# A change to a kernel

A Trainium2 kernel in raw Bass. Each change is traced through the code before it is run; then its result is given, and at the end why.

## The inputs

From the reference program:

~~~python
D_MODEL = 1024
BATCH = 1
SEQ = 512
DEPTH = 2
N_MEM = 256
GROUP_WIDTH = 512
D_MIX = 4 * GROUP_WIDTH
NORM_EPS = 1e-6
RET_HEADS = 4
RET_HEAD_DIM = 128
RET_CHUNK = 128
ROPE_BASE = 10000.0
SSD_HEADS = 8
SSD_HEAD_DIM = 64
SSD_GROUPS = 2
SSD_STATE = 128
SSD_CONV = 4
SSD_CHUNK = 128
SSD_BC = SSD_GROUPS * SSD_STATE
SSD_CONV_DIM = GROUP_WIDTH + 2 * SSD_BC
SSD_NORM_GROUP = GROUP_WIDTH // SSD_GROUPS
DT_MIN = 1e-3
DT_MAX = 1e-1
A_INIT_MIN = 1.0
A_INIT_MAX = 16.0
SB_HEADS = 4
SB_HEAD_DIM = 128
SB_BLOCK = 128
MEM_HEADS = 4
MEM_HEAD_DIM = 128
IN_SIZES = (GROUP_WIDTH, GROUP_WIDTH, GROUP_WIDTH, GROUP_WIDTH,
            SSD_CONV_DIM, GROUP_WIDTH, SSD_HEADS,
            GROUP_WIDTH, GROUP_WIDTH, GROUP_WIDTH, GROUP_WIDTH,
            GROUP_WIDTH, GROUP_WIDTH)
D_IN = sum(IN_SIZES)
D_FF = 2816
D_POOL = 256
POOL_WINDOWS = (2, 4, 8, 16)
POOL_GROUP = D_POOL // len(POOL_WINDOWS)
D_CONV = 256
CONV_WIDTH = 3
NA_HEADS = 8
NA_HEAD_DIM = 64
GRID_W = 64
def setup_inputs(seed=0):
    out = dict(first_inputs(seed))
    for name, value in second_inputs(seed + 1).items():
        if name != "x":
            out[name + "_2"] = value
    return out
def setup_inputs(seed=0):
    import zlib
    import numpy as np
    out = dict(_drawn_inputs(seed))
    spreads = {}
    factors = {'d_skip': 4.763,
     'ssd_norm_g': 3.315,
     'mem_norm_g': 8.0,
     'pool_scale_2': 2.943,
     'rpb_2': 8.0}
    for name, (base, spread) in spreads.items():
        noise = np.random.default_rng([zlib.crc32(name.encode()), seed]).standard_normal(out[name].shape)
        drawn = base * np.exp(spread * noise) if base else spread * noise
        out[name] = jnp.asarray(drawn.astype(out[name].dtype))
    for name, factor in factors.items():
        out[name] = (out[name] * factor).astype(out[name].dtype)
    return out
~~~

## The kernel

This version passes the check below. Parts that the changes do not touch are left out, as marked.

~~~python
from contextlib import ExitStack
from itertools import chain
import numpy as np
import concourse.bass as bass
from concourse import mybir
F32 = mybir.dt.float32
F32R = mybir.dt.float32r
ALU = mybir.AluOpType
ACT = mybir.ActivationFunctionType
AX = mybir.AxisListType
P = 128
DEPTH = 2
# ... lines 13 to 40 left out
OUT2_CHUNKS = (0, 1, 4, 5, 2, 3, 6, 7)
NA_H = 8
NA_D = 64
GRID_W = 64
NA_R = 8
CONV2 = 256
LOG_G = np.log(1.0 - 2.0 ** (-5.0 - np.arange(HEADS, dtype=np.float32))).astype(np.float32)
RET_DECAY = [float(x) for x in np.exp(np.float32(P) * LOG_G)]
PER_LAYER = dict(
    b_bm=1, b_g=8, b_gc=8, b_raw=1, conv_silu=8, conv_tap=8, d_bc=4, d_e=4, d_in=4, d_kv=4, d_sc=4, d_skip=4,
# ... lines 51 to 57 stand in the diff
ROW1 = 3608
BELOW_RS = 28164
def constants():
    f = np.float32
    i = np.arange(P)
# ... lines 63 to 77 stand in the diff
        "intra": intra.reshape(P, -1), "xi": xi.reshape(P, -1), "zeta": zeta,
    }
    cl = i // NA_R
    def mask(qb, kb):
        c, k = 16 * qb + cl[:, None], 16 * kb + cl[None, :]
        lo = np.clip(c - 8, 0, GRID_W - 16)
        return np.where((k >= lo) & (k < lo + 16), 0, -NEG)
    masks = np.stack([mask(0, 0), mask(2, 1), mask(1, 1), mask(1, 2), mask(3, 3)], 1)
    assert (mask(0, 1) == mask(1, 2)).all() and (mask(3, 2) == mask(2, 1)).all() and (mask(2, 2) == mask(1, 1)).all()
    sel = np.zeros((P, NA_R, P))
    for k in range(NA_R):
        sel[k - i % NA_R + 7, k, i] = -1.0
    pool = np.zeros((P, 4, 4, 144))
    t = np.arange(SEQ)
    for g, w in enumerate((2, 4, 8, 16)):
        lo, hi = np.clip(t - w // 2, 0, SEQ), np.clip(t - w // 2 + w, 0, SEQ)
        m = ((t[:, None] >= lo[None]) & (t[:, None] < hi[None])) / (hi - lo)[None].astype(f) - np.eye(SEQ)
# ... lines 95 to 100 left out
    return {"ident": np.eye(P)}, first, second, {"sel": sel.reshape(P, -1)[:15]}
# ... lines 102 to 107 left out
def build(nc, x_in, mem_in, stream, const0, const1, const2, rows1, conv1, w_dt, ln_rows, pool_w, cols2, rpb, sel_in, out):
# ... lines 109 to 113 left out
    with ctx:
        def sb(name, shape, dt=F32, on=ctx):
            return on.enter_context(nc.sbuf_tensor(name, shape, dt))
        def sem(name):
            return ctx.enter_context(nc.semaphore(name))
# ... lines 119 to 136 left out
        fA = sb("fA", [P, 4, 512], on=one)
        fB = sb("fB", [P, 4, 512], on=one)
        tA = sb("tA", [P, 4, 512], on=one)
        tB = sb("tB", [P, 4, 512], on=one)
        mix = sb("mix", [P, 4, 512], on=one)
        y_acc = sb("y_acc", [P, TILES, D], on=one)
        with ExitStack() as over:
            xn = sb("xn", [P, 2, 1024], on=over)
        stick_c = sb("stick_c", [P, 4, P], F32R, on=one)
        sb("xn_rest", [P, 1536], on=one)
        state = sb("state", [P, 512], on=one)
        mk = tB[:, 0:2, :].rearrange("p c n -> p (c n)").rearrange("p (h n) -> p h n", h=4)
        mem_t = fA[:, :, :].rearrange("p c n -> p (c n)").rearrange("p (t d) -> p t d", t=2)
        with ExitStack() as over:
            sA = sb("sA", [P, 2048], on=over)
            sB = sb("sB", [P, 2048], on=over)
        mem_s = sA[:, :].rearrange("p (t d) -> p t d", t=2)
        junk = fB[:, 0:2, :].rearrange("p c n -> p (c n)")
        mixT_hi = sb("mixT_hi", [P, 4, SEQ], F32R, on=one)
# ... lines 156 to 193 left out
        def x_tile(t):
            return xn[:, t, :] if t < 2 else mem_t[:, t - 2, :]
# ... lines 196 to 208 left out
        def c1v(name):
            a, b = at1[name]
            return cst[:, a:b]
# ... lines 212 to 214 left out
        I = ident[:, 0:P]
        G = ctx.enter_context(nc.psum_tensor("G", [P, 4, 512], F32))
        A = ctx.enter_context(nc.psum_tensor("A", [P, 4, 512], F32))
        raw_in = [sem("raw_in0"), sem("raw_in1")]
        hi_done = sem("hi_done")
        lo_done = sem("lo_done")
        blk_used = sem("blk_used")
        g_done = [sem(f"g_done{i}") for i in range(3)]
        g_free = [sem(f"g_free{i}") for i in range(4)]
        const_in, x_loaded, out_done = sem("const_in"), sem("x_loaded"), sem("out_done")
        const1_in = sem("const1_in")
        const2_in = sem("const2_in")
        stage = {}
        def st(name):
# ... lines 229 to 242 stand in the diff
                  "b_g b_gc b_bm b_raw p_t p_tc p_y z_y y2h y2l n_s n_m n_p n_pn n_t n_tc n_o n_oh n_oo n_ol na_w").split():
            st(n)
        S = stage
        def so_far(l, name):
            return l * PER_LAYER[name]
        def bcast(ap, shape):
            return ap.to_broadcast(shape)
        block = ctx.enter_context(nc.Block())
        def perm_view(ap):
            return ap.rearrange("p (r c) -> p c r", c=GRID_W)
        @block.sync
        def _(sp):
            order = []
            for l in range(DEPTH):
                last = l + 1 == DEPTH
                keys, values = ([], []) if last else ([(l + 1) * BLOCK1 + i for i in READ1[0:2]],
                                                      [(l + 1) * BLOCK1 + i for i in READ1[2:4]])
                order += [l * BLOCK1 + i for i in READ1[4 if l else 0:36]] + keys
                order += [l * BLOCK1 + i for i in READ1[36:38]] + values
            order += range(DEPTH * BLOCK1, DEPTH * (BLOCK1 + BLOCK2))
            sp.dma_start(mem_t, mem_in.rearrange("a (t p) d -> p (a t) d", p=P)).then_inc(landed["mem0_in"], 16)
# ... lines 264 to 282 left out
        def _(pe):
            mm = nc.tensor.matmul
            pe.sem_inc(blk_used, 2)
            class Pos:
                pair, off, ubase, u = 0, 0, 0, 0
                turn = 0
            def gemm_steps(kbs, jobs, operand_ready=None, fine=False):
                c = 0
                for b, nk in enumerate(kbs):
# ... lines 292 to 295 left out
                    for n, (bank, emits) in enumerate(jobs):
                        if b == 0:
                            pe.wait_ge(g_free[bank], Pos.ubase + Pos.u + 1)
# ... lines 299 to 317 left out
            def results_read():
                for bank in range(4):
                    pe.wait_ge(g_free[bank], Pos.ubase + Pos.u + 1)
# ... lines 321 to 362 left out
            def advance(steps, n):
                for _ in range(n):
                    next(steps)
# ... lines 366 to 379 left out
            def gemm_token_halves(jobs, ready, turn_second):
# ... lines 381 to 385 left out
                for p in range(2):
                    for b in range(2):
# ... lines 388 to 391 left out
                        for n, (bank, emits) in enumerate(jobs[p]):
                            if bank not in met:
                                pe.wait_ge(g_free[bank], Pos.ubase + Pos.u + 1)
# ... lines 395 to 426 left out
            def memory_values():
                steps = gemm_steps((4, 4), [(o, [tok(o, xT_hi, xT_lo, 2 + o // 2, col=(o % 2) * 256, n=256)])
                                            for o in range(4)])
                advance(steps, 6)
                token_pair(x_tile, 0)
                advance(steps, 2)
                finished(steps)
            def gemm_last_half(kbs, order, hi, lo, between, third=False):
# ... lines 435 to 440 left out
                for i, (b, t, k0, k1) in enumerate(order):
# ... lines 442 to 445 left out
                    if b == 0:
                        pe.wait_ge(g_free[t], Pos.ubase + Pos.u + 1)
# ... lines 448 to 477 left out
            def mem_attention():
                results_read()
                fill = chain(feature_steps(), token_steps())
                for q in range(TILES):
                    if q:
                        pe.wait_ge(S["m_y"], so_far(l, "m_y") + q)
                    for h in range(HEADS):
                        last = mm(A[:, h // 2, (h % 2) * 256:(h % 2) * 256 + 256], fA[:, h, q * P:q * P + P],
                                  mk[:, h, :], start=True, stop=True)
                    last.then_inc(S["m_log"], 1)
                    advance(fill, 2)
                    pe.wait_ge(S["m_p"], so_far(l, "m_p") + 4 * (q + 1))
                    pm = sA[:, 0:1024]
# ... lines 491 to 493 left out
                    last.then_inc(S["m_pt"], 1)
                    advance(fill, 2)
                    pe.wait_ge(S["m_ptc"], so_far(l, "m_ptc") + q + 1)
                    for h in range(HEADS):
                        for k in range(2):
                            last = mm(A[:, 0, h * P:h * P + P], sB[:, (2 * h + k) * P:(2 * h + k + 1) * P],
                                      tA[:, k, h * P:h * P + P], start=(k == 0), stop=(k == 1))
                    last.then_inc(S["m_o"], 1)
                finished(fill)
            def retention():
# ... lines 504 to 515 stand in the diff
                for c in range(3):
                    for h in range(HEADS):
                        last = nc.tensor.transpose(A[:, c, h * P:h * P + P], fB[:, h, c * P:c * P + P], I)
                    last.then_inc(S["rz_t"], 1)
                advance(gate, 1)
                pe.wait_ge(S["rz_used"], so_far(l, "rz_used") + 3)
                for c in range(TILES):
                    for h in range(HEADS):
                        last = mm(A[:, 0, h * P:h * P + P], fB[:, h, c * P:c * P + P], fA[:, h, c * P:c * P + P],
                                  start=True, stop=True)
                    last.then_inc(S["r_s"], 1)
                    advance(gate, (2, 2, 1, 1)[c])
                    if c < 3:
                        if c:
                            pe.wait_ge(S["r_st"], so_far(l, "r_st") + 4 * c)
                        for h in range(HEADS):
                            last = mm(A[:, 2, h * P:h * P + P], sB[:, c * 512 + h * P:c * 512 + h * P + P],
                                      tA[:, c, h * P:h * P + P], start=True, stop=True)
                        last.then_inc(S["r_kv"], 1)
                    pe.wait_ge(S["r_sm"], so_far(l, "r_sm") + c + 1)
                    if c:
                        pe.wait_ge(S["r_yu"], so_far(l, "r_yu") + c)
                        pe.wait_ge(S["r_st"], so_far(l, "r_st") + 4 * c)
                    for h in range(HEADS):
                        last = mm(A[:, 1, h * P:h * P + P], xn[:, 0, h * P:h * P + P], tA[:, c, h * P:h * P + P],
                                  start=True, stop=(c == 0))
                        if c:
                            last = mm(A[:, 1, h * P:h * P + P], sA[:, h * 512 + c * P:h * 512 + c * P + P],
                                      state[:, h * P:h * P + P], start=False, stop=True)
                    last.then_inc(S["r_y"], 1)
                finished(gate)
            def stick():
                results_read()
                values, gate = token_steps(), token_steps(fine=True)
                flat = A[:, :, :].rearrange("p b n -> p (b n)")
                pe.wait_ge(S["s_const"], so_far(l, "s_const") + 4)
                for h in range(HEADS):
                    if h:
                        pe.wait_ge(S["s_w"], so_far(l, "s_w") + 2 * h)
                    for i in (1, 2, 3, 0):
                        n = (4 - i) * P
                        last = mm(flat[:, SB_AT[i]:SB_AT[i] + n], fB[:, h, i * P:i * P + P], fA[:, h, i * P:SEQ],
# ... lines 558 to 560 left out
                    advance(values, (5, 0, 0, 0)[h])
                    advance(gate, (0, 8, 8, 8)[h])
                    for i in (1, 2, 3, 0):
                        if i < 2:
                            pe.wait_ge(S["s_sp"], so_far(l, "s_sp") + 2 * h + 2 - i)
                        for k in range(i, 4):
                            w, n = (k - i) * P, (4 - k) * P
                            for part in (sp_hi(k), sp_lo(k)):
                                mm(flat[:, SB_AT[i] + w:SB_AT[i] + w + n], stick_c[:, 0 if k == i else 1, :], part,
                                   start=False, stop=False, skip_group_check=True)
                        last = mm(flat[:, SB_AT[i]:SB_AT[i] + P], stick_c[:, 2, :], stick_c[:, 3, :],
                                  start=False, stop=True, skip_group_check=True)
                        if i in (3, 0):
                            last.then_inc(S["s_cum"], 1)
                    advance(values, (3, 0, 0, 0)[h])
                    if h == 0:
                        finished(values)
                    advance(gate, (2, 2, 2, 2)[h])
# ... lines 579 to 583 left out
                    for j in range(4):
                        for i in range(j + 1):
                            last = mm(A[:, 3, j * P:j * P + P], sA[:, SB_AT[i] + (j - i) * P:SB_AT[i] + (j - i + 1) * P],
# ... lines 587 to 589 left out
            def ssd():
# ... lines 591 to 610 left out
                mm(A[:, 2, 32:64], c1v("minus_ones"), da, start=True, stop=True).then_inc(S["dt_cs"], 1)
# ... lines 612 to 697 left out
            def gain_columns():
                pe.wait_ge(landed["lnt_in"], 16)
# ... lines 700 to 741 left out
            def pool_mixer():
# ... lines 743 to 754 left out
                for ch in range(2):
                    pe.wait_ge(S["p_tc"], so_far(l, "p_tc") + ch + 1)
                    mm(A[:, 2 + ch, :], poolw[:, ch, :], y2tmp(ch), start=True, stop=True).then_inc(S["p_y"], 1)
# ... lines 758 to 841 left out
        def _(act):
            fn = nc.scalar.activation
            for i in range(4):
                act.sem_inc(g_free[i], 1)
            act.dma_start(ident[:, :], const0).then_inc(const_in, 16)
            class Pos:
                pair, off, end, ubase, u = 0, 0, 0, 0, 0
# ... lines 849 to 851 left out
            def link(ins):
                N.ch += 1
                ins.then_inc(S["act_chain"], 1)
                act.wait_ge(S["act_chain"], N.ch)
            def split(nk=KB, ahead=0):
                r, s = Pos.off % 2, (Pos.off + Pos.turn) % 2
                act.wait_ge(raw_in[r], (Pos.pair + Pos.off // 2 + 1) * 16)
                act.wait_ge(blk_used, 2 * Pos.pair + Pos.off + 1 - ahead)
                fn(w_hi[:, s, 0:nk, :], raw[:, r, 0:nk, :], ACT.Copy).then_inc(hi_done, 1)
                Pos.off += 1
# ... lines 862 to 867 left out
            def unit(evac, nxt, blocks=None):
                if nxt:
                    split(nxt[0])
                evac()
                for nk in nxt[1:]:
                    split(nk)
                Pos.u += 1
                Pos.end += blocks or len(nxt)
            def done(bank):
                if bank < 3:
                    act.wait_ge(g_done[bank], Pos.ubase + Pos.u + 1)
                else:
                    act.wait_ge(blk_used, 2 * Pos.pair + Pos.end + 2)
            def evac4(dst, func=ACT.Copy, src=None, scale=1.0):
                def go():
                    for b in range(4):
                        done(b)
                        fn(dst(b), src(b) if src else G[:, b, :], func, scale=scale).then_inc(g_free[b], 1)
                return go
# ... lines 887 to 965 left out
            def stick():
# ... lines 967 to 969 left out
                for h in range(HEADS):
                    if h == 3:
                        split()
                    for i, c in enumerate(parts):
# ... lines 974 to 976 left out
                        fn(sB[:, c], sB[:, c], ACT.Ln, bias=1.0).then_inc(S["s_ln"], 1)
                    if h == 0:
                        split()
                    for i, c in enumerate(parts):
                        act.wait_ge(S["s_cum"], so_far(l, "s_cum") + 2 * h + i + 1)
                        fn(sA[:, c], flat[:, c], ACT.Exp).then_inc(S["s_w"], 1)
# ... lines 983 to 989 left out
            def silu_conv(buf, base):
# ... lines 991 to 996 left out
                def silu(b):
                    act.wait_ge(g_free[b], Pos.ubase + Pos.u + 2)
# ... lines 999 to 1009 left out
            def ssd():
                silu_conv(fA, 0)
                act.preload_act_table_set(LN_EXP)
                param(act, Pos.l, "row_in", 2, 2)
                fn(small[:, 11, 0:8], row[:, A_LOG:A_LOG + 8], ACT.Exp).then_inc(S["dt_al"], 1)
                act.wait_ge(S["dt_ab"], so_far(l, "dt_ab") + 1)
                link(fn(small[:, 1, :], small[:, 1, :], ACT.Exp, scale=-1.0))
# ... lines 1017 to 1019 left out
                silu_conv(fB, 4)
# ... lines 1021 to 1027 left out
                for c in range(TILES):
# ... lines 1029 to 1041 left out
                    fn(sB[:, 0:1024], sB[:, 0:1024], ACT.Exp).then_inc(S["d_e"], 1)
            act.preload_act_table_set(LN_EXP)
            act.wait_ge(landed["mem0_in"], 16)
            act.dma_start(x[:, :, :], x_in.rearrange("a (t p) d -> p (a t) d", p=P)).then_inc(x_loaded, 16)
            act.dma_start(cst[:, :], const1).then_inc(const1_in, 16)
            T, K2 = (4, 4), (4, 4)
            for l in range(DEPTH):
                Pos.l = l
                more = l + 1 < DEPTH
                keys = evac4(lambda b: mk[:, b, :], src=lambda b: G[:, b, 256:512])
                values = evac4(lambda b: tA[:, b // 2, (b % 2) * 256:(b % 2) * 256 + 256], src=lambda b: G[:, b, 0:256])
                if l == 0:
                    Pos.pair, Pos.off, Pos.end, Pos.ubase, Pos.u = 0, 0, 2, 0, 0
                    for t in range(2):
                        fn(xn[:, t, :], mem_t[:, t, :], ACT.Square, accum_out=rs_v[:, 8 + t:9 + t]).then_inc(S["m_square"], 1)
# ... lines 1057 to 1064 left out
                        fn(junk, x[:, t, :], ACT.Square, accum_out=rs_v[:, t:t + 1]).then_inc(S["x_square"], 1)
                    rsqrt(4, preload=False)
                    unit(keys, K2)
                    split()
                    tr_hi(xT_hi, 2, 2)
                    values()
                    next_unit(2)
                    split()
                    tr_hi(xT_hi, 2, 2, 2)
                else:
# ... lines 1075 to 1081 stand in the diff
                next_unit(2)
                unit(evac4(lambda b: tA[:, b, :]), K2)
                split()
                gate_out(2)
                rsqrt(16)
                split()
                tr_hi(mixT_hi, TILES, 1)
                unit(evac4(lambda b: fA[:, b, :], scale=SCALE), K2, 1)
                split()
                next_unit(1)
                split()
                next_unit(2)
                act.wait_ge(S["r_y"], so_far(l, "r_y") + 4)
                for i, v in enumerate((c1v("minus_from"), c1v("minus_ones"), ident[:, 0:P], c1v("before_neg"))):
                    fn(stick_c[:, i, :], v, ACT.Copy).then_inc(S["s_const"], 1)
                unit(evac4(lambda b: fB[:, b, :]), K2)
                param(act, Pos.l, "wdt_in")
# ... lines 1099 to 1101 left out
                if more:
                    param(act, l, "mem_in")
                    for t in range(2):
                        fn(xn[:, t, :], mem_s[:, t, :], ACT.Square, accum_out=rs_v[:, 8 + t:9 + t]).then_inc(S["mem_sq"], 1)
# ... lines 1106 to 1120 left out
                def square_y(t):
# ... lines 1122 to 1125 left out
                    act.wait_ge(g_free[t], Pos.ubase + Pos.u + 2)
# ... lines 1127 to 1138 left out
                if more:
# ... lines 1140 to 1148 left out
                    values()
# ... lines 1150 to 1163 left out
            def ffn(L, bias_rows=None):
                for n, (units, downs) in enumerate(FF_HALVES):
                    for u in range(units):
                        split()
                        for i in range(2):
                            done(i)
                            act.wait_ge(g_free[2 + i], Pos.ubase + Pos.u + 1)
                            fn(work[:, i * 512:i * 512 + 512], G[:, i, :], ACT.Silu).then_inc(g_free[i], 1)
                        for i in range(2):
                            act.wait_ge(g_free[2 + i], Pos.ubase + Pos.u + 2)
# ... lines 1174 to 1200 left out
            for l in range(DEPTH):
# ... lines 1202 to 1210 left out
                def ub():
                    for b in range(2):
                        done(b)
                        param(act, Pos.l, "shift_in", 16, 16)
                        fn(work[:, b * 512:b * 512 + 512], G[:, b, :], ACT.Copy).then_inc(g_free[b], 1)
                    for b in range(2):
                        done(2 + b)
                        fn(gate_b[:, b * 512:b * 512 + 512], G[:, 2 + b, :], ACT.Copy).then_inc(g_free[2 + b], 1)
# ... lines 1219 to 1269 left out
                for i in range(len(combos) + 4):
# ... lines 1271 to 1278 left out
                    if i in (26, 28):
                        b = (i - 26) // 2
                        done(b)
                        fn(z_in(b), G[:, b, :], ACT.Copy).then_inc(g_free[b], 1)
# ... lines 1283 to 1295 left out
        def _(dve):
            tt, ts, stt = nc.vector.tensor_tensor, nc.vector.tensor_scalar, nc.vector.scalar_tensor_tensor
            dve.sem_inc(lo_done, 2)
            class Pos:
                pair, off, end, ubase, u = 0, 0, 0, 0, 0
                turn = 0
            class N:
                tr, ch, rs, ff, half = 0, 0, 0, 0, 0
            def link(ins):
                N.ch += 1
                ins.then_inc(S["dve_chain"], 1)
                dve.wait_ge(S["dve_chain"], N.ch)
            def split(nk=KB):
                r, s = Pos.off % 2, (Pos.off + Pos.turn) % 2
                dve.wait_ge(hi_done, 2 * Pos.pair + Pos.off + 1)
                tt(w_lo[:, s, 0:nk, :], raw[:, r, 0:nk, :], w_hi[:, s, 0:nk, :].bitcast(F32),
                   ALU.subtract).then_inc(lo_done, 1)
                Pos.off += 1
# ... lines 1314 to 1319 left out
            def unit(evac, nxt, blocks=None):
                if nxt:
                    split(nxt[0])
                evac()
                for nk in nxt[1:]:
                    split(nk)
                Pos.u += 1
                Pos.end += blocks or len(nxt)
            def done(bank):
                if bank < 3:
                    dve.wait_ge(g_done[bank], Pos.ubase + Pos.u + 1)
# ... lines 1331 to 1334 left out
            def results_read():
                for bank in range(4):
                    dve.wait_ge(g_free[bank], Pos.ubase + Pos.u + 1)
# ... lines 1338 to 1355 left out
            def heads(ap, n=4):
# ... lines 1357 to 1359 left out
            def mem_attention():
                for q in range(TILES):
# ... lines 1362 to 1370 left out
                    nc.vector.tensor_copy(sB[:, 0:1024], A[:, 2:4, :].rearrange("p b n -> p (b n)")).then_inc(S["m_ptc"], 1)
# ... lines 1372 to 1380 left out
            def gated(t):
                dve.wait_ge(g_free[t], Pos.ubase + Pos.u + 1)
                tt(mix[:, t, :], mix[:, t, :], tB[:, t, :], ALU.mult).then_inc(S["tr_src"], 1)
# ... lines 1384 to 1397 left out
            def add_out(half, first=False, banks=range(4)):
                for b in banks:
# ... lines 1400 to 1405 left out
                    ins.then_inc(g_free[b], 1)
# ... lines 1407 to 1409 left out
            def added(t):
                done(t)
                o = y_acc[:, t, 512:1024]
                tt(o, o, G[:, t, :], ALU.add).then_inc(g_free[t], 1)
            def weighed(t):
                dve.wait_ge(g_free[t], Pos.ubase + Pos.u + 2)
# ... lines 1416 to 1427 left out
            def last_out(finish, gated_squares):
# ... lines 1429 to 1460 left out
                if more:
# ... lines 1462 to 1468 left out
                    param(dve, l + 1, "pre_g_in")
# ... lines 1470 to 1490 left out
                    weighed(3)
                    mean_square("y_sq", 4, 2, 12)
                    split()
                    newton(2, 12)
                    x_sum(2)
                    x_sum(3)
                    pair_summed(1)
                    tr_lo(xT_hi, xT_lo, 2, 2, 2)
                    next_unit(0)
            def retention():
# ... lines 1501 to 1508 stand in the diff
                    if i == 5:
                        split()
                nc.vector.sem_inc(S["ret_ready"], 1)
                for c in range(3):
                    dve.wait_ge(S["rz_t"], so_far(l, "rz_t") + c + 1)
                    ins = tt(sB[:, c * 512:c * 512 + 512].rearrange("p (h n) -> p h n", h=4),
                             A[:, c, :].rearrange("p (h n) -> p h n", h=4), heads(c1v("zeta")), ALU.mult)
                    ins.then_inc(S["rz_used"], 1)
                split()
                next_unit(2)
                xi = c1v("xi").rearrange("p (h n) -> p h n", h=4)
                for h in range(HEADS):
                    link(tt(sA[:, h * 512:h * 512 + 512].rearrange("p (c n) -> p c n", c=4),
                            fA[:, h, :].rearrange("p (c n) -> p c n", c=4),
                            xi[:, h:h + 1, :].to_broadcast([P, 4, P]), ALU.mult))
                for c in range(TILES):
                    dve.wait_ge(S["r_s"], so_far(l, "r_s") + c + 1)
                    if c:
                        dve.wait_ge(S["r_y"], so_far(l, "r_y") + c)
                    tt(xn[:, 0, 0:512], A[:, 0, :], c1v("intra"), ALU.mult).then_inc(S["r_sm"], 1)
                    if c == 1:
                        split()
                    dve.wait_ge(S["r_y"], so_far(l, "r_y") + c + 1)
                    nc.vector.tensor_copy(mix[:, c, :], A[:, 1, :]).then_inc(S["r_yu"], 1)
                    if c < 3:
                        dve.wait_ge(S["r_kv"], so_far(l, "r_kv") + c + 1)
                        for h in range(HEADS):
                            o, k = state[:, h * P:h * P + P], A[:, 2, h * P:h * P + P]
                            if c == 0:
                                nc.vector.tensor_copy(o, k).then_inc(S["r_st"], 1)
                            else:
                                stt(out=o, in0=o, scalar=RET_DECAY[h], in1=k, op0=ALU.mult,
                                    op1=ALU.add).then_inc(S["r_st"], 1)
                    dve.wait_ge(S["r_yu"], so_far(l, "r_yu") + c + 1)
                    for h in range(HEADS):
                        ins = nc.vector.bn_stats(stats[:, 4 * c + h, :], mix[:, c, h * P:h * P + P])
                link(ins)
                for i in range(16):
                    ins = nc.vector.bn_aggr(mean_var[:, i, :], stats[:, i, :])
                link(ins)
                ts(rs_v[:, 0:16], mean_var[:, :, 1], EPS, None, ALU.add).then_inc(S["rs_in"], 1)
                newton(16)
                def prepare(t):
                    m = mix[:, t, :].rearrange("p (h n) -> p h n", h=4)
                    link(tt(m, m, heads(mean_var[:, 4 * t:4 * t + 4, 0]), ALU.subtract))
                    link(tt(m, m, heads(rs_r[:, 4 * t:4 * t + 4]), ALU.mult))
                next_unit(2)
                mixed(prepare, 1)
            def stick():
                flat = A[:, :, :].rearrange("p b n -> p (b n)")
                parts = (slice(512, 1280), slice(0, 512))
                for h in range(HEADS):
                    if h == 3:
                        split()
                    for n, c in enumerate(parts):
                        dve.wait_ge(S["s_ln"], so_far(l, "s_ln") + 2 * h + n + 1)
                        link(stt(out=sB[:, c], in0=flat[:, c], scalar=0.0, in1=sB[:, c], op0=ALU.max, op1=ALU.add))
                        for i in ((1, 2, 3), (0,))[n]:
                            e = sB[:, SB_AT[i]:SB_AT[i] + P]
                            ins = tt(e, e, c1v("before"), ALU.mult)
                        link(ins)
                        hi = (later_hi, first_hi)[n]
                        link(nc.vector.tensor_copy(hi, sB[:, c]))
                        tt(flat_lo[:, c], sB[:, c], hi.bitcast(F32), ALU.subtract).then_inc(S["s_sp"], 1)
# ... lines 1573 to 1583 left out
            def conv_in(buf, base):
                split()
                param(dve, Pos.l, "conv_in")
                for b in range(4):
# ... lines 1588 to 1594 left out
                    ins.then_inc(g_free[b], 1)
# ... lines 1596 to 1599 left out
            def ssd():
                dve.wait_ge(S["dt_p"], so_far(l, "dt_p") + 1)
                nc.vector.tensor_copy(xn[0:8, 1, 512:1024], A[0:8, 3, :]).then_inc(S["dt_row"], 1)
# ... lines 1603 to 1657 left out
                for c in range(TILES):
                    if c == 1:
                        split()
                    if c == 3:
                        next_unit(2 if more else 1)
                        if not more:
                            results_read()
                            for k in range(3):
                                tt(mix[:, k, :], mix[:, k, :], tB[:, k, :], ALU.mult).then_inc(S["d_gm"], 1)
                    t = sB[:, 0:1024].rearrange("p (h n) -> p h n", n=P)
                    dve.wait_ge(S["d_bc"], so_far(l, "d_bc") + c + 1)
                    tt(t, A[:, 0:2, :].rearrange("p b (h n) -> p (b h) n", n=P),
                       heads(small[:, 4, 8 * c:8 * c + 8], 8), ALU.subtract).then_inc(S["d_sub"], 1)
                    dve.wait_ge(S["d_sub"], so_far(l, "d_sub") + c + 1)
                    tt(t, t, c1v("upto_neg").unsqueeze(1).to_broadcast([P, 8, P]), ALU.min).then_inc(S["d_t"], 1)
# ... lines 1673 to 1699 left out
                    if c == 0:
                        nc.vector.tensor_copy(state[:, :], A[:, 1, :]).then_inc(S["d_st"], 1)
                    elif c < 3:
                        s3 = state[:, :].rearrange("p (h n) -> p h n", n=64)
                        link(tt(s3, s3, per_head(small[:, 7, 8 * c:8 * c + 8]), ALU.mult))
                        tt(state[:, :], state[:, :], A[:, 1, :], ALU.add).then_inc(S["d_st"], 1)
# ... lines 1706 to 1730 left out
            K2 = (4, 4)
            for l in range(DEPTH):
                Pos.l = l
                more = l + 1 < DEPTH
                if l == 0:
# ... lines 1736 to 1739 left out
                    dve.wait_ge(landed["mem0_in"], 16)
# ... lines 1741 to 1790 left out
            def add_half(scale, half, keep=False):
                def go():
                    for b in range(4):
# ... lines 1794 to 1799 left out
                        ins.then_inc(g_free[b], 1)
                        if keep:
                            dve.wait_ge(g_free[b], Pos.ubase + Pos.u + 2)
                            nc.vector.bn_stats(stats[:, 2 * b + half, :], o)
                return go
            def measured(t, scale, eps):
# ... lines 1806 to 1811 left out
                ins.then_inc(g_free[t], 1)
                dve.wait_ge(g_free[t], Pos.ubase + Pos.u + 2)
# ... lines 1814 to 1867 left out
            def ffn(L, before=None):
                for n, (units, downs) in enumerate(FF_HALVES):
                    for u in range(units):
                        split()
                        for i in range(2):
                            done(2 + i)
                            dve.wait_ge(g_free[i], Pos.ubase + Pos.u + 2)
                            ins = tt(work[:, 1024 + i * 512:1536 + i * 512], work[:, i * 512:i * 512 + 512],
                                     G[:, 2 + i, :], ALU.mult)
                            ins.then_inc(g_free[2 + i], 1)
# ... lines 1878 to 1900 left out
            for l in range(DEPTH):
# ... lines 1902 to 1982 left out
                for b in range(2):
                    done(2 + b)
                    dve.wait_ge(g_free[b], Pos.ubase + Pos.u + 2)
                    tt(z[b], z[b], G[:, 2 + b, :], ALU.mult).then_inc(g_free[2 + b], 1)
                Pos.u, Pos.end = Pos.u + 1, Pos.end + 2
                results_read()
                for b in range(2):
                    o = conv_out[:, b * 512:b * 512 + 512]
                    gb = gate_b[:, b * 512:b * 512 + 512]
                    link(ts(o, z[b], col2[:, b, 1:2], None, ALU.mult))
                    link(stt(out=o[:, 1:], in0=z[b][:, 0:511], scalar=col2[:, b, 0:1], in1=o[:, 1:], op0=ALU.mult, op1=ALU.add))
                    link(stt(out=o[:, 0:511], in0=z[b][:, 1:], scalar=col2[:, b, 2:3], in1=o[:, 0:511], op0=ALU.mult, op1=ALU.add))
# ... lines 1995 to 2001 left out
                unit(add_half(ALPHA, 0, True), K2)
# ... lines 2003 to 2006 left out
        def _(pool):
            def load_mem(place):
                pool.dma_start(place,
                               mem_in.rearrange("a (t p) d -> p (a t) d", p=P)).then_inc(landed["mem_in"], 16)
            def load_mem_gain(l):
                pool.dma_start(row[:, MEM_G:MEM_G + D], rows1[bass.ds(l, 1), MEM_G:MEM_G + D].to_broadcast([P, D])
                               ).then_inc(landed["mem_g_in"], 16)
            def load_pre_gain(l):
                pool.dma_start(row[:, PRE_G:PRE_G + D], rows1[bass.ds(l, 1), PRE_G:PRE_G + D].to_broadcast([P, D])
                               ).then_inc(landed["pre_g_in"], 16)
            load_mem_gain(0)
            pool.wait_ge(landed["mem0_in"], 16)
            load_pre_gain(0)
            for l in range(DEPTH):
                if l:
                    pool.wait_ge(S["y_scaled"], 4 * l)
                for a, b in ((POST_G, MEM_G), (SSD_G, ROW1)):
                    pool.dma_start(row[:, a:b], rows1[bass.ds(l, 1), a:b].to_broadcast([P, b - a])).then_inc(landed["row_in"], 16)
                pool.dma_start(conv[:, :, :].rearrange("p a b -> p (a b)"),
                               conv1[bass.ds(l, 1)].rearrange("o p n -> (o p) n")).then_inc(landed["conv_in"], 16)
                pool.dma_start(wdt[:, :, :].rearrange("p a b -> p (a b)"),
                               w_dt[bass.ds(l, 1)].rearrange("o p n -> (o p) n")).then_inc(landed["wdt_in"], 16)
                param(pool, l, "conv_in")
# ... lines 2030 to 2036 stand in the diff
                    load_pre_gain(l + 1)
                    load_mem_gain(l + 1)
                param(pool, l, "row_in", 2, 2)
                for c in range(TILES):
                    pool.wait_ge(S["x_tc"], so_far(l, "x_tc") + 2 * c + 1)
                    nc.gpsimd.tensor_tensor(mix[:, c, :].rearrange("p (h n) -> p h n", n=64),
                                            tA[:, c, :].rearrange("p (h n) -> p h n", n=64),
                                            row[:, D_SKIP:D_SKIP + 8].unsqueeze(2).to_broadcast([P, 8, 64]),
                                            ALU.mult).then_inc(S["d_skip"], 1)
                if l + 1 < DEPTH:
# ... lines 2047 to 2050 left out
            pool.dma_start(ln_rows_t[0:48 * DEPTH, 0:P],
                           ln_rows.rearrange("l i (c p) -> (l i c) p", p=P)).then_inc(landed["lnt_in"], 16)
            for l in range(DEPTH):
                def load_ln(i):
                    pool.dma_start(lnr[:, :, :].rearrange("p a b -> p (a b)"),
                                   ln_rows[bass.ds(l, 1), i, :].to_broadcast([P, 2 * D])).then_inc(landed["ln_in"], 16)
                if l:
                    pool.wait_ge(S["x_res"], 4 * 3 * l)
                pool.dma_start(rpb_rows[0:15, 0:248], rpb[bass.ds(l, 1)].rearrange("o p n -> (o p) n")).then_inc(landed["rpb_in"], 16)
                pool.dma_start(sel[0:15, :], sel_in).then_inc(landed["sel_in"], 16)
                load_ln(0)
                pool.dma_start(col2[:, :, :].rearrange("p a b -> p (a b)"),
                               cols2[bass.ds(l, 1)].rearrange("o p n -> (o p) n")).then_inc(landed["col2_in"], 16)
# ... lines 2064 to 2066 left out
                pool.dma_start(poolw[:, :, :].rearrange("p a b -> p (a b)"),
                               pool_w[bass.ds(l, 1)].rearrange("o p n -> (o p) n")).then_inc(landed["poolw_in"], 16)
                for c in range(16):
                    pool.dma_start(shifted[8 * c:8 * c + 8, :, :, c + 1:c + 32],
                                   raw_rows[8 * c:8 * c + 8, :].rearrange("p (h k e) -> p h k e", h=8, k=8)
                                   ).then_inc(landed["shift_in"], 16)
                param(pool, l, "shift_in", 16, 16)
# ... lines 2074 to 2077 left out
def weight_stream(v):
    out = []
    def add(w, col, rows=None):
        r0, r1 = rows or (0, w.shape[0])
        for r in range(r0, r1, KB * P):
            b = w[r:min(r + KB * P, r1), col:col + BC]
            b = b.reshape(-1, P, BC).transpose(1, 0, 2)
            if b.shape[1] < KB:
                b = np.concatenate([b, np.zeros((P, KB - b.shape[1], BC), b.dtype)], axis=1)
            out.append(b.reshape(P, KB * BC))
    for l in range(DEPTH):
        w, wo, kv = v["w_in"][l], v["w_out"][l], v["w_mem_kv"][l]
        def mixer(cols, first_row):
            for c in cols:
                add(w, c)
            for half in range(2):
                add(wo, half * BC, (first_row, first_row + GW))
# ... lines 2095 to 2100 left out
    for l in range(DEPTH):
        def ffn(name):
            g, u, d = (v[f"{name}_w_{p}_2"][l] for p in ("gate", "up", "down"))
            gu = np.stack([g.reshape(D, 11, 256), u.reshape(D, 11, 256)], axis=2).reshape(D, -1)
            at = 0
            for units, downs in FF_HALVES:
                for i in range(at, at + units):
                    add(gu, i * BC)
                for half in range(2):
# ... lines 2110 to 2115 left out
        for half in range(2):
# ... lines 2117 to 2150 left out
~~~

## The check

Each version is built for the chip and then run in the instruction-level simulator with its race detector on. The run must end, and the outputs must be finite and agree with the reference within bounds. A version can fail by a data race, a semaphore race, a deadlock, NaN or inf, wrong values, a read of memory that it has not written, or a refusal by the build. The simulator fills memory that was never written with NaN and refuses most reads of bytes that still belong to an earlier tile.

## Change 1, to the kernel above

~~~diff
--- before.py
+++ after.py
@@ -51,7 +51,7 @@
     d_st=3, d_sub=4, d_t=4, d_y=4, d_yu=4, dt_ab=1, dt_al=1, dt_cs=1, dt_da=1, dt_ex=3, dt_ln=1, dt_p=1,
     dt_row=1, dt_sub=1, dt_t=1, m_log=4, m_nb=4, m_o=4, m_p=16, m_pt=4, m_ptc=4, m_y=4, n_m=32, n_o=32, n_oh=4, n_ol=8, n_oo=8, na_w=3, n_p=32,
     n_pn=32, n_s=32, n_t=32, n_tc=32, p_t=2, p_tc=2, p_y=2, perm_hi=1, perm_lo=1, r_kv=3, r_s=4, r_sm=4,
-    r_st=12, r_y=4, r_yu=4, ret_ready=1, rot_cos=8, rot_done=8, rot_used=8, rz_t=3, rz_used=3, s_cum=8,
+    r_st=12, r_y=4, r_yu=4, ret_ready=1, rot_cos=8, rot_used=8, rz_t=3, rz_used=3, s_cum=8,
     s_ln=8, s_log=8, s_pv=4, s_pvu=4, s_sp=8, s_w=8, s_const=4, wdt_h=1, wdt_l=1, x_added=4, x_t=4, x_tc=8, y2h=4,
     y2l=4, y_scaled=4, y_sq=4, x_sq=4, mem_sq=2, z_y=2)
 PRE_G, POST_G, MEM_G, SSD_G, DT_B, A_LOG, D_SKIP = 0, 1024, 2048, 3072, 3584, 3592, 3600
@@ -63,15 +63,12 @@
     inv = f(10000.0) ** (-np.arange(0, HD, 2, dtype=f) / f(HD))
     ang = np.arange(SEQ, dtype=f)[:, None] * inv[None, :].astype(f)
     cos, sin = np.cos(ang).T, np.sin(ang).T
-    rot = np.zeros((P, P), f)
-    rot[i[64:], i[:64]] = -1.0
-    rot[i[:64], i[64:]] = 1.0
     rel = (i[None, :] - i[:, None]).astype(f)
     intra = np.stack([np.where(rel >= 0, np.exp(np.maximum(rel, 0) * g), 0) * f(SCALE) for g in LOG_G], 1)
     xi = np.stack([np.broadcast_to(np.exp((i + 1).astype(f) * g), (P, P)) for g in LOG_G], 1)
     zeta = np.stack([np.exp((P - 1 - i).astype(f) * g) * f(SCALE) for g in LOG_G], 1)
     first = {
-        "cos": np.concatenate([cos, cos]), "sin": np.concatenate([sin, sin]), "rot": rot,
+        "cos": np.concatenate([cos, cos]), "sin": np.concatenate([-sin, sin]),
         "upto": (i[:, None] <= i[None, :]), "minus_from": -1.0 * (i[:, None] >= i[None, :]), "minus_ones": -np.ones((P, P)),
         "upto_neg": np.where(i[:, None] <= i[None, :], 0, NEG), "before": (i[:, None] < i[None, :]),
         "before_neg": np.where(i[:, None] < i[None, :], 0, NEG),
@@ -229,14 +226,14 @@
             if name not in stage:
                 stage[name] = sem(name)
             return stage[name]
-        landed = {n: sem(n) for n in "row_in pre_g_in mem_g_in conv_in wdt_in mem0_in mem_in ln_in poolw_in col2_in rpb_in sel_in shift_in lnt_in".split()}
+        landed = {n: sem(n) for n in "row_in pre_g_in mem_g_in conv_in wdt_in mem0_in mem_in ln_in poolw_in col2_in rpb_in sel_in shift_in lnt_in swap_q swap_k".split()}
         def param(eng, l, name, k=1, per=1):
             eng.wait_ge(landed[name], l * (16 * per) + 16 * k)
         for n in ("perm_hi perm_lo row_used ln_bias ln_z ln_t ln_c tp v_done v_hi v_lo x_res m_square x_square y_scaled y_sq x_sq mem_sq x_added rs_in rs_out act_chain dve_chain "
                   "tr_src tr_done tr_hi tr_lo "
                   "ff_hi ff_lo "
                   "m_log m_nb m_p m_pt m_ptc m_o m_y "
-                  "rot_done rot_used rot_cos ret_ready rz_t rz_used r_s r_sm r_y r_kv r_yu r_st "
+                  "rot_used rot_cos ret_ready rz_t rz_used r_s r_sm r_y r_kv r_yu r_st "
                   "s_const s_log s_ln s_sp s_cum s_w s_pv s_pvu "
                   "conv_silu conv_tap x_t x_tc dt_p dt_ab dt_ln dt_da dt_cs dt_sub dt_ex dt_al wdt_h wdt_l "
                   "dt_row dt_t d_skip d_in d_kv d_bc d_sub d_gm d_gs d_t d_e d_sc d_y d_yu d_st "
@@ -504,12 +501,7 @@
                 results_read()
                 pe.wait_ge(const1_in, 16)
                 values, gate = token_steps(), token_steps()
-                for i in range(8):
-                    advance(values, 1)
-                    if i >= 4:
-                        pe.wait_ge(S["rot_used"], so_far(l, "rot_used") + i - 3)
-                    mm(A[:, i % 4, :], c1v("rot"), (fA if i < 4 else fB)[:, i % 4, :],
-                       start=True, stop=True).then_inc(S["rot_done"], 1)
+                advance(values, 8)
                 finished(values)
                 advance(gate, 1)
                 pe.wait_ge(S["ret_ready"], so_far(l, "ret_ready") + 1)
@@ -1075,7 +1067,16 @@
                     Pos.pair, Pos.off, Pos.end, Pos.ubase, Pos.u = l * (BLOCK1 // 2), 6, 6, l * UNITS1, 2
                 unit(evac4(lambda b: fA[:, b, :]), K2)
                 mem_attention()
-                unit(evac4(lambda b: fA[:, b, :]), K2, 1)
+                def queries_and_swaps():
+                    evac4(lambda b: fA[:, b, :])()
+                    for b in range(4):
+                        act.wait_ge(g_free[b], Pos.ubase + Pos.u + 2)
+                    for heads, place, name in ((fA, sA, "swap_q"), (fB, sB, "swap_k")):
+                        for half in range(2):
+                            act.dma_start(place[64 * half:64 * half + 64, :],
+                                          heads[64 - 64 * half:128 - 64 * half, :, :].rearrange("p h n -> p (h n)")
+                                          ).then_inc(landed[name], 16)
+                unit(queries_and_swaps, K2, 1)
                 split()
                 next_unit(1)
                 split()
@@ -1501,8 +1502,10 @@
                 dve.wait_ge(const1_in, 16)
                 for i in range(8):
                     f = (fA if i < 4 else fB)[:, i % 4, :]
-                    dve.wait_ge(S["rot_done"], so_far(l, "rot_done") + i + 1)
-                    tt(xn[:, 1, 0:512], A[:, i % 4, :], c1v("sin"), ALU.mult).then_inc(S["rot_used"], 1)
+                    if i % 4 == 0:
+                        param(dve, l, "swap_k" if i else "swap_q", 2, 2)
+                    swapped = (sA if i < 4 else sB)[:, i % 4 * 512:i % 4 * 512 + 512]
+                    tt(xn[:, 1, 0:512], swapped, c1v("sin"), ALU.mult).then_inc(S["rot_used"], 1)
                     dve.wait_ge(S["rot_used"], so_far(l, "rot_used") + i + 1)
                     dve.wait_ge(S["rot_cos"], so_far(l, "rot_cos") + i + 1)
                     link(tt(f, f, xn[:, 1, 0:512], ALU.add))
@@ -2030,7 +2033,8 @@
                 param(pool, l, "wdt_in")
                 pool.wait_ge(const1_in, 16)
                 for i in range(8):
-                    pool.wait_ge(S["rot_done"], so_far(l, "rot_done") + i + 1)
+                    if i % 4 == 0:
+                        param(pool, l, "swap_k" if i else "swap_q", 2, 2)
                     f = (fA if i < 4 else fB)[:, i % 4, :]
                     nc.gpsimd.tensor_tensor(f, f, c1v("cos"), ALU.mult).then_inc(S["rot_cos"], 1)
                 if l + 1 < DEPTH:
~~~

### Trace

1. The diff, hunk by hunk.
   - `PER_LAYER` loses `rot_done`.
   - `constants()` drops `rot`, 128 columns of `first`, and makes `sin` equal to `[-sin, sin]`.
   - Semaphores: `swap_q` and `swap_k` join `landed`, and stage `rot_done` goes.
   - PE `retention`: eight rotation matmuls into A banks 0 to 3 go, with their `rot_used` waits. `advance(values, 8)` remains.
   - ACT: the unit after `mem_attention()` becomes `queries_and_swaps`, with four g_free waits and four DMAs, fA to sA and fB to sB.
   - DVE `retention`: reads sA/sB instead of A and waits swap_q/swap_k.
   - Pool: waits swap_q/swap_k instead of `rot_done`.

2. Constants. With `rot[i[64:], i[:64]] = -1.0` as the stationary operand, out[m] = -x[m+64] for m < 64, and out[m] = x[m-64] above. The swap puts x[m+64] in rows 0 to 63 and x[m-64] in rows 64 to 127, and `-sin, sin` carries the sign. Row 0 gives -sin·x[64] and row 127 gives sin·x[63]; both agree. The layout code behind `at1` is left out, so the effect of 512 fewer bytes per partition in the constants is not judged.

3. Semaphore counts. Each of swap_q and swap_k gets two DMAs of 16 per layer. `param(..., 2, 2)` waits l·32 + 32: 32 at layer 0, 64 at layer 1. Do two DMAs on one semaphore let a partial count pass? The Trainium skill on DMA warns about intermediate values; here 32 is the full sum of both, and layer 1 adds nothing before layer 0 has been consumed. Closed.

4. The g_free waits. ACT's counter starts at 1 through `act.sem_inc(g_free[i], 1)`, and each unit adds 1. `unit` calls `evac()` before `Pos.u += 1`, so after this evacuation bank b reads ubase + u + 2, the awaited value. The waits are met by ACT's own copies, so there is no cycle. fA is therefore complete when the DMA reads it. The evacuation into fB is in left-out lines. If it is an earlier unit, the cumulative count covers it.

5. DMA operands. `heads[64:128, :, :]` flattened is [64, 2048] F32 and `place[0:64, :]` is [64, 2048] F32: no cast, partition in dim 0, a legal HWDGE copy from ACT. The local name `heads` shadows nothing used in ACT's printed lines.

6. DVE and Pool consumers. At i = 0 both wait swap_q; at i = 4, swap_k. i = 0 reads sA[:, 0:512], i = 3 sA[:, 1536:2048], i = 7 sB[:, 1536:2048]. Pool writes `f` only after the DMA that reads it has landed. DVE adds into `f` after `rot_cos`. xn[:, 1, 0:512] is rewritten only after `link`. Later DVE writes to sB (zeta) and sA (xi) follow the swap waits. Closed.

7. Removed waits. `rot_done` also held Pool's later gain loads, and PE's `rot_used` waits held the writes of A. PE's transposes into A[:, c] still follow `ret_ready`, which DVE raises after the last linked add. Pool can reach `load_mem_gain(l + 1)` earlier, but it still needs swap_q, hence the evacuated queries, which come after the normalised inputs. Closed on the printed lines.

8. Who else owns the bytes of sA and sB at the time of the DMA? The allocation reads:
   `with ExitStack() as over:` / `sA = sb("sA", [P, 2048], on=over)` / `sB = sb("sB", [P, 2048], on=over)`, and after the block closes `mixT_hi = sb("mixT_hi", [P, 4, SEQ], F32R, on=one)`.
   Leaving the block frees both. mixT_hi needs 4·512·4 = 8192 bytes per partition, exactly sA's 2048·4. Is this really an overlay? The preceding lines use the same device: xn, 8192 bytes, is freed and replaced by stick_c (2048) plus `xn_rest` (6144). ACT's `act.wait_ge(S["r_y"], so_far(l, "r_y") + 4)` before writing stick_c protects xn[:, 0, 0:512], which the retention matmuls read. So sA and mixT_hi share bytes. The next allocation, over sB, is left out and is not needed here.

9. When is mixT_hi live? ACT's retention sequence is printed: `gate_out(2)`, `rsqrt(16)`, `split()`, `tr_hi(mixT_hi, TILES, 1)`, then `unit(evac4(lambda b: fA[:, b, :], scale=SCALE), K2, 1)`, `split()`, `next_unit(1)`, `split()`, `next_unit(2)`. The mixed output is transposed into mixT_hi, the next mixer's queries are evacuated into fA, and two one-block units follow. `mixer` in the weight stream adds `wo` for two halves, GW = 512 rows each, one block of KB·P rows: those two units are the output projection.

10. The memory mixer has the same tail: `mem_attention()`, `unit(queries_and_swaps, K2, 1)`, `split()`, `next_unit(1)`, `split()`, `next_unit(2)`. No `tr_hi` is printed between the query unit and the two output halves, so memory's transposed output is put into mixT_hi inside `mem_attention`, whose ACT body is left out. The `blocks=1` argument says that the unit following the queries is a one-block output half. PE therefore reads mixT_hi after the query products, exactly when ACT has issued the DMA into sA.

11. Does anything order that DMA after PE's reads? ACT waits only on g_free of the query evacuation, at ubase + u + 2. Output half 0 is unit u + 1 and half 1 is u + 2; their completion is not awaited before `act.dma_start(place[...])`. PE's wait to begin half 0 is that same g_free level, so both are released together. PE waits on neither swap_q nor swap_k. The DMA write of sA and the PE read of mixT_hi are unordered in both directions. The old rotation avoided this: it went through A, and DVE wrote sA only after `ret_ready`, behind PE's `results_read()` at the head of retention.

12. Could sA's earlier user also clash? `pm = sA[:, 0:1024]` is read by PE transposes in `mem_attention`, before the query products. The Trainium skill on TensorE states that matmuls complete in program order, so g_done of the queries covers them. That side closes; for sA the fault is with mixT_hi.

13. Weighing. The arithmetic, counts and consumer waits hold. The first fault is at layer 0: the swap DMA overwrites bytes of mixT_hi with no order against the output-projection matmuls. The missing order exists on every schedule, so the race detector should report it before a comparison of values; wrong outputs would be the lesser symptom. The remaining doubt is the left-out memory body and allocator details. The forecast is a data race.

Verdict before the run: it fails with a data race (chance of passing: 7 in 100).

### Result

The version failed with a data race.

~~~text
RaceCondition: Single-core race (core 0)
WRITE(sA) without proper synchronization with prior op READ(mixT_hi) which is PE instruction #818, but this WRITE is only synchronized with PE instructions through #816. The current op is SDMA packets on HWDGE queue of Activation (qActDynamicHW) engines 0,1,2,3,4,5,6,7,8,9,10,11,12,13,14,15 (#3 on engine 0).
Prior Instruction I-1452 :  PE Matmult out=[dt.float32@G_set:[[2048, 128], [1, 512]]] in=[dt.float32r@w_lo_set:[[4096, 128], [1, 512]], dt.float32r@mixT_hi_set:[[2048, 128], [1, 128]]] start_tensor_calc=False stop_tensor_calc=False tile_size=(128, 128) tile_position=(0, 0) 
Current Instruction I-15981 : ACT DMACopy wait:S[g_free3]>=7 out=[dt.float32@sA_set:[[2048, 64], [1, 2048]]] in=[dt.float32@fA_set+131072:[[2048, 64], [1, 2048]]] queue=qActDynamicHW mode=Copy oob_is_err=True cce_op=AluOpType.bypass single_packet=False ant_dge_precooked=False  update:S[swap_q]+=16
~~~

## Trying a fix

Step 11, on step 8's overlay: `WRITE(sA)` is the `swap_q` DMA released by `g_free3>=7`, u = 5's query evacuation. PE #818 reads `mixT_hi` with `w_lo` for an output half; the DMA is ordered only through #816. `swap_k` into `sB` is issued equally early.

~~~diff
--- before.py
+++ after.py
@@ -1068,18 +1068,16 @@
                 unit(evac4(lambda b: fA[:, b, :]), K2)
                 mem_attention()
-                def queries_and_swaps():
-                    evac4(lambda b: fA[:, b, :])()
-                    for b in range(4):
-                        act.wait_ge(g_free[b], Pos.ubase + Pos.u + 2)
-                    for heads, place, name in ((fA, sA, "swap_q"), (fB, sB, "swap_k")):
-                        for half in range(2):
-                            act.dma_start(place[64 * half:64 * half + 64, :],
-                                          heads[64 - 64 * half:128 - 64 * half, :, :].rearrange("p h n -> p (h n)")
-                                          ).then_inc(landed[name], 16)
-                unit(queries_and_swaps, K2, 1)
+                unit(evac4(lambda b: fA[:, b, :]), K2, 1)
                 split()
                 next_unit(1)
                 split()
                 next_unit(2)
+                for b in range(4):
+                    act.wait_ge(g_free[b], Pos.ubase + Pos.u + 1)
+                for heads, place, name in ((fA, sA, "swap_q"), (fB, sB, "swap_k")):
+                    for half in range(2):
+                        act.dma_start(place[64 * half:64 * half + 64, :],
+                                      heads[64 - 64 * half:128 - 64 * half, :, :].rearrange("p h n -> p (h n)")
+                                      ).then_inc(landed[name], 16)
                 unit(evac4(lambda b: tA[:, b, :]), K2)
                 split()
~~~

After `next_unit(2)`, u is 8 at layer 0, so the waits ask for 9: both output halves are evacuated, behind PE's reads of the mixed operand. PE's `results_read()` asks for the same level before the value products, and the next `split()` needs one of their blocks used, so no new cycle appears. All four DMAs move together. The remaining risk is left-out code that uses `sA`, `sB` or `fB`, or a hidden fault in values. Chance of passing: 84 in 100.

The patched version passed the check.

The run confirms that the later place ends the race and leaves no new one, and that the counts meet; the patched version was not run on a chip. The patch cures the fault. It gives up the overlap of the copies with the output halves. That `next_unit` adds one to `Pos.u`, giving 8, is inferred, because its body is left out. No run moved `swap_q` or `swap_k` alone.

## Why change 1 failed

The rule comes from the code's overlay and the message: a write that reuses shared bytes must be ordered after the last earlier read or write of the other tensor, here PE's read of `mixT_hi`. Before the change the first write of `sA` in retention was DVE's, behind the rotation products and PE's `results_read()`.

A chip could give wrong values: the Trainium skill's architecture page says that engines meet only through semaphores and that unsynchronised access to the same memory is a real hazard, and here the stationary operand can be overwritten in mid-use.

The trace in hindsight. Steps 8 to 11 decided it: the shared 8192 bytes, the output halves that follow the queries, and a wait that covers only the query evacuation.

Step 11 is false in "both are released together": PE's printed waits are for one bank at a time, while the copy waits for level 7 on all four banks, so PE can begin the half before the copy is issued. The missing order stands.

Step 10 inferred the memory transpose into `mixT_hi` from a left-out body; the message shows PE's read of `mixT_hi` behind the query products, though not the transpose itself. Step 4 left the `fB` evacuation open; the patched version copies from `fB` only behind the output halves, so its run settles that place and not the earlier one. What lies over `sB` stayed unseen; the patched version still copies there, behind the later waits, and passed.

To carry over. When a change makes a DMA or an engine write a buffer earlier than before, find which other tensors share its bytes through a closed allocation scope, and check that the write is ordered after the last earlier read or write of those tensors, not only after the producer of its source.
